# A change to a kernel

A Trainium2 kernel in raw Bass. Each change is traced through the code before it is run; then its result is given, and at the end why.

## The inputs

From the reference program:

~~~python
D_MODEL = 1024
BATCH = 1
SEQ = 512
DEPTH = 2
MIX_WIDTH = D_MODEL
SGU_CHUNK = 128
SGU_WIDTH = MIX_WIDTH // 2
SGU_GROUPS = 4
SGU_GROUP_DIM = SGU_WIDTH // SGU_GROUPS
ATT_WIDTH = MIX_WIDTH - SGU_WIDTH
ATT_HEAD_DIM = 64
ATT_HEADS = ATT_WIDTH // ATT_HEAD_DIM
IDX_HEADS = 4
IDX_HEAD_DIM = 64
TOPK_MAX = 256
ROPE_THETA = 500000.0
ROPE_FRACTION = 4
D_FF = 2816
Q_BLOCK = 128
RMS_EPS = 1e-6
N_MOD = 9
OFF_SGU_U = 0
OFF_SGU_V = OFF_SGU_U + SGU_WIDTH
OFF_Q = OFF_SGU_V + SGU_WIDTH
OFF_K = OFF_Q + ATT_WIDTH
OFF_V = OFF_K + ATT_WIDTH
OFF_IQ = OFF_V + ATT_WIDTH
OFF_IK = OFF_IQ + IDX_HEADS * IDX_HEAD_DIM
OFF_IW = OFF_IK + IDX_HEAD_DIM
PROJ_WIDTH = OFF_IW + IDX_HEADS
DEPTH_2 = 1
MEM_LEN = 256
HEAD_DIM = 64
LRU_WIDTH = D_MODEL // 2
LRU_BLOCKS = 8
LRU_BLOCK_W = LRU_WIDTH // LRU_BLOCKS
CONV_W = 4
LRU_C = 8.0
MOBA_HEADS = 4
MOBA_WIDTH = MOBA_HEADS * HEAD_DIM
MOBA_BLOCK = 256
MOBA_TOPK = 3
Q_CHUNK = 128
MEM_HEADS = 4
MEM_WIDTH = MEM_HEADS * HEAD_DIM
def setup_inputs(seed=0):
    out = dict(first_inputs(seed))
    for name, value in second_inputs(seed + 1).items():
        if name != "x":
            out[name + "_2"] = value
    return out
def setup_inputs(seed=0):
    import zlib
    import numpy as np
    out = dict(_drawn_inputs(seed))
    spreads = {}
    factors = {'ada_b': 2.798,
     'norm_ffn1': 8.0,
     'norm_mix': 5.538,
     'sgu_b': 8.0,
     'norm_ffn2': 8.0,
     'ffn1_norm_2': 6.474,
     'mix_norm_2': 4.797,
     'mem_norm_2': 8.0,
     'lru_conv_b_2': 10.167,
     'lru_a_b_2': 64.0,
     'lru_x_b_2': 45.988,
     'moba_q_norm_2': 27.766,
     'moba_k_norm_2': 24.904,
     'mem_q_norm_2': 8.0,
     'mem_k_norm_2': 8.0,
     'ffn2_norm_2': 21.596}
    for name, (base, spread) in spreads.items():
        noise = np.random.default_rng([zlib.crc32(name.encode()), seed]).standard_normal(out[name].shape)
        drawn = base * np.exp(spread * noise) if base else spread * noise
        out[name] = __import__('jax').numpy.asarray(drawn.astype(out[name].dtype))
    for name, factor in factors.items():
        out[name] = (out[name] * factor).astype(out[name].dtype)
    return out
~~~

## The kernel

This version passes the check below. Parts that the changes do not touch are left out, as marked.

~~~python
import numpy as np
import concourse.bass as bass
from concourse import mybir
from concourse.alu_op_type import AluOpType as ALU
F32 = mybir.dt.float32
F32R = mybir.dt.float32r
I32 = mybir.dt.int32
ACT = mybir.ActivationFunctionType
AX = mybir.AxisListType
P = 128
D = 1024
T = 512
# ... lines 13 to 29 left out
HD = 64
HEADS = 8
# ... lines 32 to 61 left out
def memory(nc):
# ... lines 63 to 86 left out
    m.other = [at(f"other{j}", 96 * K + j * UNIT_A * 4 + spare, [2, T]) for j in range(2)]
    m.lowA = [at(f"lowA{j}", 120 * K + j * UNIT_A * 4 + spare, [2, T], F32R) for j in range(2)]
    m.lowB = [at(f"lowB{j}", 144 * K + j * UNIT_A * 4 + spare, [2, T], F32R) for j in range(2)]
    m.hs = m.other[0]
    m.rx = m.other[0]
    m.nf = m.other[1]
# ... lines 93 to 113 left out
    m.ix = at("ix", g, [3, T])
    m.ixH = at("ixH", g, [3, T], F32R)
    m.rl = at("rl", g + 6 * K, [2, T])
    m.full = at("full", 80 * K, [4, T])
# ... lines 118 to 167 left out
    m.sp = small("sp", [6, 4])
# ... lines 169 to 178 left out
def sp_units(sp, m, s, src, u0, n, size):
    with sp.Fori(0, n // 2) as i:
        for j in range(2):
            sp.wait_ge(s.low, u0 + 2 * i + j + 1)
            sp.dma_start(m.wraw[:, j, 0:size], src(2 * i + j)).then_inc(s.full[j], 16)
def sp_unit(sp, m, s, src, u, size):
    sp.wait_ge(s.low, u + 1)
    sp.dma_start(m.wraw[:, u % 2, 0:size], src).then_inc(s.full[u % 2], 16)
# ... lines 187 to 192 left out
def act_high(act, nc, m, s, u, j, pair, size):
    act.wait_ge(s.full[j], 16 * (pair + 1))
# ... lines 195 to 206 left out
def pe_tiles(pe, nc, m, s, u, slot, banks, right, rows, waits=None, by_row=False):
    pe.wait_ge(s.low, u + 3)
    order = [(k, j) for k in range(rows) for j in range(2)] if by_row else [(k, j) for j in range(2) for k in range(rows)]
    for n, (k, j) in enumerate(order):
# ... lines 211 to 217 left out
def pe_rows(pe, nc, m, s, u, left, outs):
    pe.wait_ge(s.low, u + 3)
    for tt, out in enumerate(outs):
# ... lines 221 to 309 left out
class Ffn:
    def __init__(self, n, u0, y0, norm, after, ahead):
        self.n, self.u0, self.y0, self.norm, self.after, self.ahead = n, u0, y0, norm, after, ahead
# ... lines 313 to 369 left out
        for u, n, f, after in ((self.u0, IN_A, self.f0, UNIT_A), (self.ub, IN_B, self.f0 + FT_A, UNIT_B)):
# ... lines 371 to 418 left out
    def sp(self, sp, m, s, w_in, w_a, w_b, mod=None):
        def pairs(u, src, n):
            with sp.Fori(0, n) as i:
                for g in range(2):
                    for j in range(2):
                        sp.wait_ge(s.low, u + 4 * i + 2 * g + j + 1)
                        sp.dma_start(m.wraw[:, j, 0:UNIT], src(4 * i + 2 * g + j)).then_inc(s.full[j], 16)
# ... lines 426 to 449 left out
def dve_update(dve, nc, m, s, u, gate, after=None):
# ... lines 451 to 489 left out
class Attention:
# ... lines 491 to 497 left out
    def of(self, n):
        q, k, mask, tiles = self.head(n % HEADS, n // HEADS)
        return q, k, mask, tiles * P, tiles
    def pe(self, pe, nc, m, s):
        def scores(n):
            q, k, _, w, _ = self.of(n)
# ... lines 504 to 507 left out
        def turn(n):
            _, _, _, w, tiles = self.of(n)
# ... lines 510 to 512 left out
            for b in range(tiles):
                mm = nc.tensor.transpose(m.bank[5 + n % 3][:, b * P:(b + 1) * P], m.p[:, n % 3, b * P:(b + 1) * P], m.ident)
            mm.then_inc(s.tr, 1)
        def product(n):
            i, h = n // HEADS, n % HEADS
            _, _, _, w, tiles = self.of(n)
# ... lines 519 to 521 left out
            for b in range(tiles):
                mm = nc.tensor.matmul(m.bank[i % 2][:, h * HD:(h + 1) * HD], m.pT[:, n % 3, b * P:(b + 1) * P],
                                      self.value(h, b), start=(b == 0), stop=(b == tiles - 1))
# ... lines 525 to 534 left out
    def dve(self, dve, nc, m, s, premask=None):
        def mask(n):
            q, k, mask, w, _ = self.of(n)
# ... lines 538 to 545 left out
        def copy(n):
            w = self.of(n)[3]
# ... lines 548 to 571 left out
    def act(self, act, nc, m, s):
        def exponential(n):
            w = self.of(n)[3]
# ... lines 575 to 596 left out
class Projections:
# ... lines 598 to 601 left out
    def banks(self, pe, s, n):
        if n >= 2:
            pe.wait_ge(s.ev, self.ev0 + 2 * n - 2)
# ... lines 605 to 613 left out
    def take(self, act, nc, s, n, outs, func=ACT.Copy):
        act_next(act, nc, self.m, s, self.u0 + n, UNIT)
        for j, (out, bank) in enumerate(outs):
            act.wait_ge(s.mm, 4 + 2 * (self.u0 + n) + j + 1)
            nc.scalar.activation(out, bank, func).then_inc(s.ev, 1)
# ... lines 619 to 624 left out
class Mix1:
    def __init__(self, m, u0, y0, norm, after):
        self.m, self.u0, self.y0, self.norm, self.after = m, u0, y0, norm, after
# ... lines 628 to 634 left out
    def pe(self, pe, nc, m, s):
        u0 = self.u0
        proj = Projections(m, u0, 0, self.norm.a)
        h, tiles, rows = proj.h, (lambda n: proj.pe_tiles(pe, nc, s, n)), (lambda n: proj.pe_rows(pe, nc, s, n))
        pe.wait_ge(s.mod_taken, 6)
        proj.pe_tiles(pe, nc, s, 0, lambda k: proj.pe_first(pe, s, k))
        tiles(1)
        pe.wait_ge(s.ev, 2)
# ... lines 643 to 648 left out
        pe.wait_ge(s.rope, 3)
        for n, (i, hh) in enumerate(self.index):
# ... lines 651 to 657 left out
        tiles(4)
        tiles(5)
# ... lines 660 to 667 left out
        for n in range(6, 10):
            tiles(n)
        rows(10)
        rows(11)
        pe.wait_ge(s.ev, 24)
        pe.wait_ge(s.ao, 4)
        pe.wait_ge(s.parts, 8)
        self.attention.pe(pe, nc, m, s)
        pe_mixed_out(pe, nc, m, s, u0 + MIX1_PROJ, self.y0)
    def act_parts(self, act, nc, m, s, n):
        for j in range(4):
            act.wait_ge(s.rope, 3 + 4 * n + j + 1)
            nc.scalar.activation((m.qH, m.kH)[n][:, j], m.full[:, j], ACT.Copy).then_inc(s.hparts, 1)
    def pool_parts(self, pool, nc, m, s):
        for n, (high, low) in enumerate(((m.qH, m.lowA), (m.kH, m.lowB))):
            for j in range(4):
                pool.wait_ge(s.hparts, 4 * n + j + 1)
                nc.gpsimd.tensor_tensor(low[j // 2][:, j % 2], m.full[:, j], f(high[:, j]), ALU.subtract).then_inc(s.parts, 1)
    def act(self, act, nc, m, s):
        u0 = self.u0
        proj = Projections(m, u0, 0, self.norm.a)
        cols = lambda n, t, c, func=ACT.Copy: proj.cols(act, nc, s, n, t, c, func)
        rows = lambda n, t, c, func=ACT.Copy: proj.rows(act, nc, s, n, t, c, func)
        proj.take(act, nc, s, 0, [(m.ix[:, 2], m.bank[0][:]), (m.rl[:, 0], m.bank[1][:])])
        cols(1, m.ix, 0)
        rows(2, m.va, 0, ACT.Gelu)
        rows(3, m.va, 1, ACT.Gelu)
        act.wait_ge(s.wtd, 1)
        for n, (i, hh) in enumerate(self.index):
            act.wait_ge(s.lg, n + 1)
            if n >= 2:
                act.wait_ge(s.lacc, n - 1)
            w = (i + 1) * P
            nc.scalar.activation(m.rl[:, n % 2, 0:w], m.bank[4 + n % 4][:, 0:w], ACT.Relu).then_inc(s.relu, 1)
        cols(4, m.u, 0, ACT.Gelu)
        cols(5, m.u, 1, ACT.Gelu)
        cols(6, m.q, 0)
        cols(7, m.q, 1)
        cols(8, m.k, 0)
        cols(9, m.k, 1)
        rows(10, m.v, 0)
        self.act_parts(act, nc, m, s, 0)
        rows(11, m.v, 1)
        self.act_parts(act, nc, m, s, 1)
        self.attention.act(act, nc, m, s)
        act_mixed_out(act, nc, m, s, u0 + MIX1_PROJ, self.after)
    def dve(self, dve, nc, m, s, gate):
        def rotate(x, other, out):
            dve.drain()
            nc.vector.tensor_tensor(m.ra[:], x, m.cos[:], ALU.mult)
            nc.vector.tensor_tensor(m.rb[:], other, m.sin[:], ALU.mult)
            dve.drain()
            return nc.vector.tensor_tensor(out, m.ra[:], m.rb[:], ALU.add)
        dve.wait_ge(s.swap[0], 16 * 8)
        for j in (2, 0, 1):
            rotate(m.ix[:, j], m.other[j // 2][:, j % 2], m.ra[:])
            dve_split(dve, nc, m.ra[:], m.ixH[:, j], m.lowB[j // 2][:, j % 2]).then_inc(s.rope, 1)
        dve.wait_ge(s.wt, 1)
        nc.vector.tensor_copy(m.wi[:], m.bank[7][:, 0:IDX_HEADS * TT]).then_inc(s.wtd, 1)
        score = [m.masks[:, ALIBI_AT[i]:ALIBI_AT[i] + (i + 1) * P] for i in range(TT)]
        for n, (i, hh) in enumerate(self.index):
            dve.wait_ge(s.relu, n + 1)
            w = m.wi[:, 4 * i + hh:4 * i + hh + 1]
            dve.drain()
            if hh == 0:
                nc.vector.tensor_scalar(score[i], m.rl[:, n % 2, 0:(i + 1) * P], w, None, ALU.mult).then_inc(s.lacc, 1)
            else:
                nc.vector.scalar_tensor_tensor(out=score[i], in0=m.rl[:, n % 2, 0:(i + 1) * P], scalar=w, in1=score[i],
                                               op0=ALU.mult, op1=ALU.add).then_inc(s.lacc, 1)
            if hh == IDX_HEADS - 1:
                dve.drain()
                diagonal = score[i][:, i * P:(i + 1) * P]
                nc.vector.tensor_tensor(diagonal, diagonal, m.tri, ALU.min)
        for i in range(1, TT):
            for _ in range(TOPK // 8):
                dve.drain()
                nc.vector.max(m.m8[:], score[i])
                dve.drain()
                nc.vector.match_replace(score[i], m.m8[:], score[i], TAKEN)
            dve.drain()
            nc.vector.tensor_scalar(score[i], score[i], (BELOW + TAKEN) / 2, NEG, ALU.is_gt, ALU.mult)
        dve.wait_ge(s.ev, 12)
        for g in range(4):
            dve.wait_ge(s.sgu, g + 1)
            dve.drain()
# ... lines 753 to 763 stand in the diff
    SUMS = (6, 7, 0, 1, 2, 3, 4, 5)
    CHAIN = 8
    def __init__(self, m, u0, y0, norm, after):
        self.m, self.u0, self.y0, self.norm, self.after = m, u0, y0, norm, after
        def head(h, i):
            m = self.m
            if h < 4:
                return ((pair(m.qH, h, i * P, P), low_pair(m.lowA, h, i * P, P)),
                        (pair(m.qH, h + 4, 0, (i + 1) * P), low_pair(m.lowA, h + 4, 0, (i + 1) * P)),
                        m.mdh[:, h % 2, 0:(i + 1) * P], i + 1)
            return ((pair(m.cqH, h - 4, i * P, P), pair(m.lowB[0], h - 4, i * P, P)),
                    (pair(m.memkH, h - 4, 0, 256), pair(m.memkL, h - 4, 0, 256)), m.none[:], 2)
        def value(h, b):
            return self.m.mv[:, b, h * HD:(h + 1) * HD] if h < 4 else self.m.memv[:, b, (h - 4) * HD:(h - 3) * HD]
        self.attention = Attention(head, value)
    def chain(self, r):
        m = self.m
        x = m.q[:, r] if r < 4 else (m.cq[:, r - 4] if r < 6 else m.memk[:, r - 6])
        return x, (4 if r < 6 else 2), (8 * r if r < 7 else 52)
    def normalized(self, r):
        return self.m.nf[:, r % 2, 0:self.chain(r)[1] * P]
    def act_spread(self, act, nc, m, s, r):
        _, tiles, at = self.chain(r)
        if r == 0:
            act.wait_ge(s.hn, 1)
        if r >= 2:
            act.wait_ge(s.hx, r - 1)
        nc.scalar.activation(m.rx[:, r % 2, 0:tiles * P].rearrange("p (t e) -> p t e", e=HD),
                             m.hr[:, at:at + 2 * tiles].unsqueeze(2).to_broadcast([P, 2 * tiles, HD]), ACT.Copy)\
            .then_inc(s.rxd, 1)
    def act_high(self, act, nc, m, s, r):
        act.wait_ge(s.hq, r + 1)
        nc.scalar.activation(self.parts(r)[0], self.normalized(r), ACT.Copy).then_inc(s.hparts, 1)
    def pool_parts(self, pool, nc, m, s):
        for r in range(self.CHAIN):
            high, low = self.parts(r)
            pool.wait_ge(s.hparts, r + 1)
            nc.gpsimd.tensor_tensor(low, self.normalized(r), f(high), ALU.subtract).then_inc(s.parts, 1)
    def parts(self, r):
        m = self.m
        if r < 4:
            return m.qH[:, r], m.lowA[r // 2][:, r % 2]
        return (m.cqH[:, r - 4], m.lowB[0][:, r - 4]) if r < 6 else (m.memkH[:, r - 6], m.memkL[:, r - 6])
    def pe(self, pe, nc, m, s):
        proj = Projections(m, self.u0, 4, self.norm.a)
        proj.pe_tiles(pe, nc, s, 0, lambda k: proj.pe_first(pe, s, k))
        def head_sums(at):
            for n in (at, at + 1):
                _, tiles, col = self.chain(self.SUMS[n])
                pe.wait_ge(s.hsq, n + 1)
                for tt in range(tiles):
                    mm = nc.tensor.matmul(m.bank[4][:, col + 2 * tt:col + 2 * tt + 2], m.hs[:, n % 2, tt * P:(tt + 1) * P],
                                          m.sel, start=True, stop=True)
                mm.then_inc(s.hss, 1)
        def spread(r):
            pe.wait_ge(s.rxd, r + 1)
            if r >= 3:
                pe.wait_ge(s.hq, r - 2)
            for tt in range(self.chain(r)[1]):
                mm = nc.tensor.transpose(m.bank[5 + r % 3][:, tt * P:(tt + 1) * P], m.rx[:, r % 2, tt * P:(tt + 1) * P],
                                         m.ident)
            mm.then_inc(s.hx, 1)
        proj.pe_tiles(pe, nc, s, 1)
        head_sums(0)
        proj.pe_tiles(pe, nc, s, 2)
        proj.pe_tiles(pe, nc, s, 3)
        head_sums(2)
        proj.pe_tiles(pe, nc, s, 4)
        head_sums(4)
        pe.wait_ge(s.gw, 16)
        for n in range(8):
            pe.wait_ge(s.xb, n % 4 + 1)
            if n >= 3:
                pe.wait_ge(s.sgm, n - 2)
            nc.tensor.matmul(m.bank[5 + n % 3][:], m.gatew[:, n // 4, n % 4], m.xb[:, n % 4], start=True, stop=True)\
                .then_inc(s.ga, 1)
        proj.pe_tiles(pe, nc, s, 5)
        head_sums(6)
        proj.pe_tiles(pe, nc, s, 6)
        pe.wait_ge(s.sgm, 8)
# ... lines 844 to 849 left out
        pe.wait_ge(s.ev, 20)
        self.attention.pe(pe, nc, m, s)
        pe_mixed_out(pe, nc, m, s, self.u0 + MIX2_PROJ, self.y0)
    def act(self, act, nc, m, s):
        proj = Projections(m, self.u0, 4, self.norm.a)
        ig = self.input_gate
        def squares(at):
            for n in (at, at + 1):
                x, tiles, _ = self.chain(self.SUMS[n])
                if n >= 2:
                    act.wait_ge(s.hss, n - 1)
                nc.scalar.activation(m.hs[:, n % 2, 0:tiles * P], x, ACT.Square).then_inc(s.hsq, 1)
# ... lines 862 to 865 left out
        act.wait_ge(s.ev, 10)
        squares(2)
        proj.cols(act, nc, s, 3, m.q, 1)
        act.wait_ge(s.ev, 12)
# ... lines 870 to 876 left out
        act.wait_ge(s.ev, 14)
# ... lines 878 to 910 left out
    def dve(self, dve, nc, m, s):
        vec = lambda at: m.vec[:, at:at + 1]
        for c in range(4):
            dve.wait_ge(s.ev, 4 + c + 1)
# ... lines 915 to 922 left out
            dve.drain()
            dve.wait_ge(s.et, 4 + c + 1)
            nc.vector.tensor_tensor(m.la[:], m.lx[:, c], m.lx[:, c], ALU.mult)
            dve.drain()
            nc.vector.scalar_tensor_tensor(out=m.rg[:, c], in0=m.la[:], scalar=1.0, in1=m.rg[:, c], op0=ALU.add,
                                           op1=ALU.mult).then_inc(s.m2, 1)
            if c == 0:
                dve.wait_ge(s.hss, self.CHAIN)
                nc.vector.tensor_scalar(m.hv[:], m.bank[4][:, 0:56], 1.0 / HD, EPS, ALU.mult, ALU.add).then_inc(s.hvar, 1)
        newton(dve, nc, s.hrt, 1, m.hv[:], m.hr[:], m.ht[:]).then_inc(s.hn, 1)
        def normalize(r):
            x, tiles, _ = self.chain(r)
            if r >= 2:
                dve.wait_ge(s.parts, r - 1)
            dve.wait_ge(s.hx, r + 1)
            nc.vector.scalar_tensor_tensor(out=self.normalized(r), in0=x, scalar=vec(V_GAINS + r // 2),
                                           in1=m.bank[5 + r % 3][:, 0:tiles * P], op0=ALU.mult, op1=ALU.mult)\
                .then_inc(s.hq, 1)
        def recur(c):
            dve.drain()
            nc.vector.tensor_tensor(m.la[:], m.xb[:, c], self.input_gate(c), ALU.mult)
            dve.wait_ge(s.mult, c + 1)
            nc.vector.memset(m.rg[:, c, 0:1], 1.0)
            dve.drain()
            nc.vector.tensor_tensor(m.la[:], m.la[:], m.rg[:, c], ALU.mult)
            dve.drain()
            nc.vector.tensor_tensor_scan(m.lb[:], m.lx[:, c], m.la[:], 0.0, ALU.mult, ALU.add)
            dve.drain()
            dve.wait_ge(s.ev, 14 + c + 1)
            nc.vector.tensor_tensor(m.la[:], m.lb[:], m.gl[:, c], ALU.mult)
            dve_split(dve, nc, m.la[:], m.guH[:, c], m.guL[:, c])
        dve.wait_ge(s.sgm, 8)
        recur(0)
        normalize(0)
        normalize(1)
        recur(1)
        normalize(2)
        normalize(3)
        recur(2)
        recur(3)
        for r in range(4, self.CHAIN):
            normalize(r)
        def mask_ready(n):
            if n % HEADS < 4:
                dve.wait_ge(s.mkd, n // HEADS * 4 + n % HEADS + 1)
        self.attention.dve(dve, nc, m, s, mask_ready)
        dve_update(dve, nc, m, s, self.u0 + MIX2_PROJ, lambda d: 1.0, self.after)
    def pool_masks(self, pool, nc, m, s):
        for i in range(TT):
            for h in range(4):
                before = HEADS * i + h - 2 if h >= 2 else HEADS * (i - 1) + h + 2
                if h >= 2 or i:
                    pool.wait_ge(s.sm, before + 1)
                else:
                    pool.wait_ge(s.ev, 20)
                w = (i + 1) * P
                nc.gpsimd.tensor_scalar(m.mdh[:, h % 2, 0:w], m.masks[:, ALIBI_AT[i]:ALIBI_AT[i] + w], 4.0 ** -(h + 1), None,
                                        ALU.mult).then_inc(s.mkd, 1)
def dve_decay_rates(dve, nc, m, s):
    lam, (size, e, z, z2, minus, rate) = m.vec[:, V_LAM:V_LAM + 4], [m.sp[:, j] for j in range(6)]
    nc.vector.scalar_tensor_tensor(out=size, in0=lam, scalar=-1.0, in1=lam, op0=ALU.mult, op1=ALU.max).then_inc(s.lam, 1)
    dve.wait_ge(s.elam, 1)
    nc.vector.tensor_scalar(z, e, 2.0, None, ALU.add)
    dve.drain()
    nc.vector.reciprocal(z, z)
    dve.drain()
    nc.vector.tensor_tensor(z, z, e, ALU.mult)
    dve.drain()
    nc.vector.tensor_tensor(z2, z, z, ALU.mult)
    nc.vector.memset(rate, 1.0 / 17)
    for n in range(15, 0, -2):
        dve.drain()
        nc.vector.tensor_tensor(rate, rate, z2, ALU.mult)
        dve.drain()
        nc.vector.tensor_scalar(rate, rate, 1.0 / n, None, ALU.add)
    nc.vector.tensor_scalar(size, lam, -1.0, 0.0, ALU.mult, ALU.max)
    dve.drain()
    nc.vector.scalar_tensor_tensor(out=rate, in0=rate, scalar=2.0, in1=z, op0=ALU.mult, op1=ALU.mult)
    dve.drain()
    nc.vector.tensor_tensor(rate, rate, size, ALU.add)
# ... lines 1003 to 1016 stand in the diff
    for q in range(OUT_UNITS):
        pe.wait_ge(s.y, y0 + 2 * q + 2)
        pe_tiles(pe, nc, m, s, u + q, q % 2, [m.bank[4 + 2 * (q % 2)][:], m.bank[5 + 2 * (q % 2)][:]], cat, KD)
def act_mixed_out(act, nc, m, s, u, after):
    for q in range(OUT_UNITS):
        act_next(act, nc, m, s, u + q, UNIT)
        after.act_square(act, nc, m, s, 2 * q)
        after.act_square(act, nc, m, s, 2 * q + 1)
def signals(nc, tag, first):
    s = Signals()
    s.all = []
    def new(name):
        s.all.append(nc.alloc_semaphore(f"{tag}_{name}"))
        return s.all[-1]
    s.full = [new("full0"), new("full1")]
    s.high = new("high")
    s.low = new("low")
    s.mm = new("mm")
    s.silu = new("silu")
    s.ufree = new("ufree")
    s.gu = new("gu")
    s.y = new("y")
    s.sq = new("sq")
    s.acc = new("acc")
    s.ss = new("ss")
    s.var = new("var")
    s.rt = new("rt")
    s.dg = new("dg")
    s.spread = new("spread")
    s.tt = new("tt")
    s.hh = new("hh")
    s.hl = new("hl")
    s.ev = new("ev")
    s.sm = new("sm")
    s.sc = new("sc")
    s.ex = new("ex")
    s.pc = new("pc")
    s.tr = new("tr")
    s.av = new("av")
    s.on = new("on")
    s.bt = new("bt")
    s.cl = new("cl")
    s.hparts = new("hparts")
    s.parts = new("parts")
    s.ch = new("ch")
    if first:
        s.swap = [new("swap0"), new("swap1"), new("swap2")]
        s.clear = new("clear")
        s.mod_full = [new("mod_full0"), new("mod_full1")]
        s.mod_used = new("mod_used")
        s.mod_mm = new("mod_mm")
        s.mod_taken = new("mod_taken")
        s.par = new("par")
        s.rope = new("rope")
        s.lg = new("lg")
        s.relu = new("relu")
        s.wt = new("wt")
        s.wtd = new("wtd")
        s.lacc = new("lacc")
        s.sgw = new("sgw")
        s.sgu = new("sgu")
        s.ao = new("ao")
    else:
        s.vec = new("vec")
        s.dist = new("dist")
        s.gw = new("gw")
        s.mem = new("mem")
        s.lam = new("lam")
        s.elam = new("elam")
        s.c8 = new("c8")
        s.none = new("none")
        s.xb = new("xb")
        s.ga = new("ga")
        s.sgm = new("sgm")
        s.et = new("et")
        s.m2 = new("m2")
        s.mult = new("mult")
        s.hsq = new("hsq")
        s.hss = new("hss")
        s.hvar = new("hvar")
# ... lines 1097 to 1127 left out
            sp.wait_ge(s.cx, 16)
        @block.vector
        def _(dve):
            nc.vector.memset(m.ones[:], 1.0)
            nc.vector.memset(m.zero[:], 0.0)
            nc.vector.memset(m.halfpi[:], float(np.pi / 2)).then_inc(s.ms, 1)
            dve.wait_ge(s.ld, 32)
            nc.vector.tensor_copy(m.warm[:], m.ident)
            nc.vector.tensor_copy(m.ang[:], m.pos[:])
            dve.drain()
            nc.vector.tensor_scalar(m.ang[:], m.ang[:], m.freq, None, ALU.mult)
            dve.drain()
            nc.vector.tensor_scalar(m.turn[:], m.ang[:], float(1 / (2 * np.pi)), MAGIC, ALU.mult, ALU.add)
            dve.drain()
            nc.vector.tensor_scalar(m.turn[:], m.turn[:], -MAGIC, None, ALU.add)
            for part in TWO_PI_PARTS:
                dve.drain()
                nc.vector.scalar_tensor_tensor(out=m.ang[:], in0=m.turn[:], scalar=-part, in1=m.ang[:], op0=ALU.mult, op1=ALU.add)
            dve.drain()
            nc.vector.tensor_scalar(m.ang[:], m.ang[:], 3.1415925, -3.1415925, ALU.min, ALU.max)
            dve.drain()
            nc.vector.scalar_tensor_tensor(out=m.turn[:], in0=m.ang[:], scalar=-1.0, in1=m.ang[:], op0=ALU.mult, op1=ALU.max)\
                .then_inc(s.ang, 1)
            dve.wait_ge(s.sil, 1)
            dve.wait_ge(s.bias, 16)
            for c in range(2):
                for k in range(KD):
                    dve.drain()
                    if k % 4 == 0:
                        dve.wait_ge(s.big[2 * c + k // 4], 16)
                    last = mod_add(nc, m, m.mod_big[:, 2 * c + k // 4, k % 4], k)
                last.then_inc(s.sum, 1)
                dve.wait_ge(s.red, c + 1)
                at = (N_MOD - 2 + c) * KD
                nc.vector.tensor_tensor(m.mod[:, at + 2 * KD:at + 3 * KD], m.bank[6][:, 8:8 + KD], m.mod_b[:, at:at + KD], ALU.add)
        @block.tensor
        def _(pe):
            for c in range(2):
                pe.wait_ge(s.sum, c + 1)
                mod_reduce(nc, m, 6).then_inc(s.red, 1)
        @block.scalar
        def _(act):
            act.wait_ge(s.c, 16)
            nc.scalar.activation(m.csil[:], m.csil[:], ACT.Silu).then_inc(s.sil, 1)
            act.wait_ge(s.ms, 1)
            act.wait_ge(s.ang, 1)
            nc.scalar.activation(m.sin[:], m.ang[:], ACT.Sin)
            nc.scalar.activation(m.cos[:], m.turn[:], ACT.Sin, scale=-1.0, bias=m.halfpi[:])
def layer_block(nc, m, s, a, l):
    norms = [Norm(0, 0), Norm(1, 1, y0=KD, warm=BETWEEN), Norm(2, 2, y0=2 * KD, warm=BETWEEN)]
    ffn1 = Ffn(0, L_FFN1, 0, norms[0], norms[1], UNIT)
    mix = Mix1(m, L_MIX, 2 * KD, norms[1], norms[2])
    ffn2 = Ffn(1, L_FFN2, 3 * KD, norms[2], None, 0)
    mod1, mod2 = Modulation(a["ada_w"][l], 0, 3), Modulation(a["ada_w"][l], 6, None)
    hH, hL = (lambda k: m.hH[:, k]), (lambda k: m.hL[:, k])
    shift = lambda chunk: (lambda k: m.mod[:, chunk * KD + k:chunk * KD + k + 1])
    scale = lambda k: m.A[:, k:k + 1]
    gate = lambda d: m.gate[:, d:d + 1]
    def dve_scale_of(dve, n):
        dve.drain()
        at = (3 * n + 1) * KD
        nc.vector.scalar_tensor_tensor(out=m.A[:], in0=m.mod[:, at:at + KD], scalar=1.0, in1=m.gains[:, n * KD:(n + 1) * KD],
                                       op0=ALU.add, op1=ALU.mult)
        dve.drain()
    with nc.Block() as block:
        @block.sync
        def _(sp):
            w_in = lambda g: (lambda i: a["ffn_in"][(2 * l + g) * IN_UNITS + i])
            w_a = lambda g: (lambda i: a["ffn_out_a"][(2 * l + g) * OUT_UNITS + i])
            w_b = lambda g: (lambda i: a["ffn_out_b"][(2 * l + g) * OUT_UNITS + i])
            sp.dma_start(m.mod_b[:], a["ada_b"][l]).then_inc(s.par, 16)
            sp.dma_start(m.gains[:], a["gains"][l]).then_inc(s.par, 16)
            ffn1.sp(sp, m, s, w_in(0), w_a(0), w_b(0), mod1)
            sp_units(sp, m, s, lambda i: a["mix"][l, i], L_MIX, 2, UNIT)
            sp.wait_ge(s.mod_mm, 6)
            sp.dma_start(m.sguT[:], a["sgu_w"][l]).then_inc(s.par, 16)
            sp.dma_start(m.sgub[0:1], a["sgu_b"][l]).then_inc(s.par, 16)
            sp.dma_start(m.masks[:, 0:P], a["causal"]).then_inc(s.par, 16)
            unit = lambda n: sp_unit(sp, m, s, a["mix"][l, n], L_MIX + n, UNIT)
            unit(2)
# ... lines 1208 to 1223 stand in the diff
        def _(pool):
            pool.sem_inc(s.low, 2)
            runs = lambda x: ((x.u0, IN_A, UNIT), (x.ua, OUT_UNITS, UNIT_A), (x.ub, IN_B, UNIT), (x.uc, OUT_UNITS, UNIT_B))
            for run in runs(ffn1):
                pool_low(pool, nc, m, s, *run)
            pool.wait_ge(s.low, L_MIX + 2)
            nc.gpsimd.memset(m.other[0][:], 0.0)
            nc.gpsimd.memset(m.other[1][:], 0.0).then_inc(s.clear, 1)
            pool_low(pool, nc, m, s, L_MIX, 4, UNIT)
            pool.wait_ge(s.par, 80)
            nc.gpsimd.affine_select(out=m.sguT[:], in_=m.sguT[:], pattern=[[0, 4], [1, P]], compare_op=ALU.is_ge, fill=0.0,
                                    base=0, channel_multiplier=-1).then_inc(s.sgw, 1)
            pool_low(pool, nc, m, s, L_MIX + 4, MIX1_PROJ - 4, UNIT)
            mix.pool_parts(pool, nc, m, s)
            pool_low(pool, nc, m, s, L_MIX + MIX1_PROJ, OUT_UNITS, UNIT)
            for run in runs(ffn2):
                pool_low(pool, nc, m, s, *run)
        @block.scalar
        def _(act):
            act.sem_inc(s.silu, 2)
            for d in range(KD):
                norms[0].act_square(act, nc, m, s, d)
            act_high(act, nc, m, s, 0, 0, 0, UNIT)
            act_high(act, nc, m, s, 1, 1, 0, UNIT)
            norms[0].act_sqrt(act, nc, m, s)
            norms[0].act_apply(act, nc, m, s, hH, shift(0))
            ffn1.act(act, nc, m, s)
            norms[1].act_sqrt(act, nc, m, s)
            norms[1].act_apply(act, nc, m, s, hH, shift(3))
            mix.act(act, nc, m, s)
            norms[2].act_sqrt(act, nc, m, s)
            norms[2].act_apply(act, nc, m, s, hH, shift(6))
            ffn2.act(act, nc, m, s)
        @block.vector
        def _(dve):
            dve.sem_inc(s.ufree, 2)
            dve.sem_inc(s.y, 4)
            dve.sem_inc(s.mod_used, MOD_SLOTS)
            nc.vector.tensor_copy(m.mod[:, 0:2 * KD], m.mod[:, N_MOD * KD:(N_MOD + 2) * KD])
            for d in range(KD):
                norms[0].dve_add(dve, nc, m, s, d)
            dve.wait_ge(s.par, 32)
            dve_scale_of(dve, 0)
            norms[0].dve_rsqrt(dve, nc, m, s)
            norms[0].dve_apply(dve, nc, m, s, hH, hL, scale, shift(0))
            ffn1.dve(dve, nc, m, s, gate, mod1, half_gate=2)
            dve_scale_of(dve, 1)
            norms[1].dve_rsqrt(dve, nc, m, s)
            mod1.dve_take(dve, nc, m, s, 5, 0)
            norms[1].dve_apply(dve, nc, m, s, hH, hL, scale, shift(3))
            mix.dve(dve, nc, m, s, lambda d: m.mod[:, 5 * KD + d:5 * KD + d + 1])
            dve_scale_of(dve, 2)
            norms[2].dve_rsqrt(dve, nc, m, s)
            norms[2].dve_apply(dve, nc, m, s, hH, hL, scale, shift(6))
            ffn2.dve(dve, nc, m, s, gate, mod2, half_gate=8)
        @block.tensor
        def _(pe):
            pe.sem_inc(s.mm, 4)
            norms[0].pe_sum(pe, nc, m, s)
            norms[0].pe_spread(pe, nc, m, s)
            ffn1.pe(pe, nc, m, s, mod1)
            norms[1].pe_sum(pe, nc, m, s)
            norms[1].pe_spread(pe, nc, m, s)
            mix.pe(pe, nc, m, s)
            norms[2].pe_sum(pe, nc, m, s)
            norms[2].pe_spread(pe, nc, m, s)
            ffn2.pe(pe, nc, m, s, mod2)
    with nc.Block() as block:
        @block.gpsimd
        def _(pool):
            for x in s.all:
                pool.sem_clear(x)
def second_block(nc, m, s, a):
    norms = [Norm(0, None), Norm(1, 0, tokens=256, src=lambda m: m.mem), Norm(2, 1, y0=0, warm_bank=5),
             Norm(3, 2, y0=2 * KD, warm=BETWEEN),
             Norm(4, 3, y0=3 * KD, warm=BETWEEN)]
    ffn1 = Ffn(0, S_FFN1, KD, norms[2], norms[3], UNIT)
    mix = Mix2(m, S_MIX, 3 * KD, norms[3], norms[4])
    ffn2 = Ffn(1, S_FFN2, 4 * KD, norms[4], None, 0)
    hH, hL = (lambda k: m.hH[:, k]), (lambda k: m.hL[:, k])
# ... lines 1304 to 1306 left out
    half = lambda d: 0.5
    with nc.Block() as block:
# ... lines 1309 to 1345 left out
        def _(act):
# ... lines 1347 to 1362 left out
            for n, t in enumerate((m.memk, m.memv)):
                act_next(act, nc, m, s, n, UNIT)
                for j in range(2):
                    act.wait_ge(s.mm, 4 + 2 * n + j + 1)
                    nc.scalar.activation(t[:, j], m.bank[2 * n + j][:, 0:256], ACT.Copy).then_inc(s.ev, 1)
# ... lines 1368 to 1377 left out
        def _(dve):
# ... lines 1379 to 1393 left out
            for n in (2, 3, 4):
# ... lines 1395 to 1399 left out
                if n == 2:
                    ffn1.dve(dve, nc, m, s, half)
                elif n == 3:
                    mix.dve(dve, nc, m, s)
                else:
                    ffn2.dve(dve, nc, m, s, half)
        @block.tensor
        def _(pe):
# ... lines 1408 to 1417 left out
            pe.wait_ge(s.ev, 4)
# ... lines 1419 to 1468 left out
def constants():
    c = np.zeros((P, C_WIDTH), np.float32)
    c[:, C_IDENT:C_IDENT + P] = np.eye(P)
    half = HD // 8
# ... lines 1473 to 1476 left out
    inv = np.float32(500000.0) ** (-np.arange(0, 2 * half, 2, dtype=np.float32) / np.float32(2 * half))
    for d in range(P):
        if d % HD < 2 * half:
            c[d, C_FREQ] = inv[d % half] * (-1 if d % HD < half else 1)
# ... lines 1481 to 1534 left out
~~~

## The check

Each version is built for the chip and then run in the instruction-level simulator with its race detector on. The run must end, and the outputs must be finite and agree with the reference within bounds. A version can fail by a data race, a semaphore race, a deadlock, NaN or inf, wrong values, a read of memory that it has not written, or a refusal by the build. The simulator fills memory that was never written with NaN and refuses most reads of bytes that still belong to an earlier tile.

## Change 1, to the kernel above

~~~diff
--- before.py
+++ after.py
@@ -753,11 +753,11 @@
             nc.vector.tensor_tensor(m.ra[:], m.u[:, g], m.bank[4 + g][:], ALU.mult).then_inc(s.ao, 1)
             dve_split(dve, nc, m.ra[:], m.guH[:, g], m.guL[:, g])
         for n, x in enumerate((m.q, m.k)):
-            dve.wait_ge(s.swap[1 + n], 16 * 8)
+            dve.wait_ge(s.swap[1 + n], 16 * (4 if n else 8))
             for j in range(4):
                 if n:
                     dve.wait_ge(s.parts, j + 1)
-                rotate(x[:, j], m.other[j // 2][:, j % 2], m.full[:, j]).then_inc(s.rope, 1)
+                rotate(x[:, j], m.u[:, j] if n else m.other[j // 2][:, j % 2], m.full[:, j]).then_inc(s.rope, 1)
         self.attention.dve(dve, nc, m, s)
         dve_update(dve, nc, m, s, self.u0 + MIX1_PROJ, gate, self.after)
 class Mix2:
@@ -1003,14 +1003,14 @@
     dve.drain()
     nc.vector.tensor_scalar(minus, rate, -8.0, None, ALU.mult)
     nc.vector.tensor_scalar(rate, rate, 8.0, None, ALU.mult).then_inc(s.c8, 1)
-def sp_swap(sp, m, x, tiles, sem):
+def sp_swap(sp, others, x, tiles, sem):
     half = HD // 8
     for lo in (0, HD):
         for e in range(2):
             to, of = lo + half * e, lo + half * (1 - e)
-            for j in range(2):
-                n = min(tiles - 2 * j, 2)
-                sp.dma_start(m.other[j][to:to + half, 0:n], x[of:of + half, 2 * j:2 * j + n]).then_inc(sem, 16)
+            for j, other in enumerate(others):
+                n = min(tiles - 2 * j, tiles // len(others) + tiles % 2)
+                sp.dma_start(other[to:to + half, 0:n], x[of:of + half, 2 * j:2 * j + n]).then_inc(sem, 16)
 def pe_mixed_out(pe, nc, m, s, u, y0):
     pe.wait_ge(s.cl, TT)
     cat = lambda k: (m.guH[:, k], m.guL[:, k])
@@ -1208,16 +1208,16 @@
             unit(3)
             sp.wait_ge(s.ev, 4)
             sp.wait_ge(s.clear, 1)
-            sp_swap(sp, m, m.ix, 3, s.swap[0])
+            sp_swap(sp, m.other, m.ix, 3, s.swap[0])
             sp_units(sp, m, s, lambda i: a["mix"][l, 4 + i], L_MIX + 4, 6, UNIT)
             sp.wait_ge(s.ev, 16)
             sp.wait_ge(s.rope, 3)
-            sp_swap(sp, m, m.q, 4, s.swap[1])
+            sp_swap(sp, m.other, m.q, 4, s.swap[1])
             unit(10)
+            sp.wait_ge(s.ev, 20)
+            sp.wait_ge(s.ao, 4)
+            sp_swap(sp, [m.u], m.k, 4, s.swap[2])
             unit(11)
-            sp.wait_ge(s.ev, 20)
-            sp.wait_ge(s.rope, 7)
-            sp_swap(sp, m, m.k, 4, s.swap[2])
             sp_units(sp, m, s, lambda i: a["mix"][l, MIX1_PROJ + i], L_MIX + MIX1_PROJ, OUT_UNITS, UNIT)
             ffn2.sp(sp, m, s, w_in(1), w_a(1), w_b(1), mod2)
         @block.gpsimd
~~~

### Trace

1. The diff, in order.
   - `Mix1.dve` rotation loop: the wait on `s.swap[2]` drops from 128 to 64. For k the swapped operand becomes `m.u[:, j]` instead of `m.other[j // 2][:, j % 2]`.
   - `sp_swap`: takes a list `others` instead of `m`; the DMA count per call becomes 4 times the list length, and `n` has a new formula.
   - `layer_block` sync queue: the calls for `m.ix` and `m.q` pass `m.other`. The k swap now targets `[m.u]`, waits on `s.ao` 4 instead of `s.rope` 7, and stands with its `s.ev` 20 wait between `unit(10)` and `unit(11)`.

2. Does the new `n` keep the old shapes? For `m.ix`, tiles=3 and two buffers: `3 // 2 + 3 % 2` = 2, so j=0 gives min(3,2)=2 and j=1 gives min(1,2)=1. For `m.q`, tiles=4: 2 and 2. For `m.k`, one buffer: `4 // 1 + 0` = 4, min(4,4)=4, so one DMA covers tiles 0:4. Shapes agree with the slices of x.

3. Semaphore totals. The q swap issues 2·2·2 = 8 DMAs, 128 in all, matching `16 * 8` for n=0. The k swap issues 2·2·1 = 4 DMAs, 64 in all, matching `16 * 4`. Both wait for the complete total of their own semaphore, which is the condition the Trainium skill's page "DMA: Bandwidth & Descriptors" gives for all data having landed.

4. Contents of `m.u` outside the swapped rows. `half` is 8, so the DMAs write rows 0-15 and 64-79. `m.other` held zeros elsewhere through the pool memsets; `m.u` holds Gelu results elsewhere. Does this leak into k? The product is `other * m.sin`. `constants()` sets `C_FREQ` only where `d % HD < 2 * half`, that is rows 0-15 and 64-79. Other rows have a frequency left at its initial zero, so `m.ang` is 0 there, the MAGIC rounding gives 0, and `Sin` of 0 should be 0. A finite Gelu value times 0 adds nothing. Both 64-row halves are covered by the two values of `lo`.

5. Is `m.u` free when the DMA writes? Its readers are `nc.vector.tensor_tensor(m.ra[:], m.u[:, g], ...).then_inc(s.ao, 1)` for g = 0..3; `s.ao` reaches 4 only as the fourth completes. Its writers, `cols(4, m.u, 0, ...)` and `cols(5, m.u, 1, ...)`, come before units 8 and 9 on the ScalarE queue and are covered by `s.ev` 20. The removed `s.rope` 7 wait protected `m.other` from q's rotation, which the k swap no longer touches. The address of `m.u` is in a left-out line, so an overlap with `m.full` cannot be judged.

6. Counting `s.ev`: `take` adds one per output, and each unit has two outputs, as `pe.wait_ge(s.ev, self.ev0 + 2 * n - 2)` and `pe.wait_ge(s.ev, 24)` after twelve units confirm. Unit n leaves `s.ev` at 2n+2. So 20 means that units 0..9 have been evicted, unit 9 (`cols(9, m.k, 1)`) included.

7. What does the eviction of unit 9 need? `take` begins with `act_next(act, nc, self.m, s, self.u0 + n, UNIT)` and only then performs the two activations that raise `s.ev`. The body of `act_next` is left out, but its lookahead can be derived. ScalarE starts the layer with `act_high(..., 0, 0, 0, UNIT)` and `act_high(..., 1, 1, 0, UNIT)`, two units before any `act_next`. Thereafter there is one conversion per unit up to the mixer, whose `take` calls one `act_next` per unit. The weight ring has two slots: `m.wraw[:, u % 2]`, and `sp_unit` waits `s.low` ≥ u+1, which with the initial `pool.sem_inc(s.low, 2)` means unit u-2 is through. With two converted ahead and one conversion per turn, `act_next(u)` converts unit u+2, and `act_high` begins with `act.wait_ge(s.full[j], 16 * (pair + 1))`.

8. Does that lookahead fit the old queue? Before the first swap, SP issues units 0-1, `unit(2)`, `unit(3)`, then waits `s.ev` 4. That value needs units 0 and 1 evicted, so `act_next` for 0 and 1 needs units 2 and 3: both issued. Next SP issues units 4..9 and waits `s.ev` 16, which needs `act_next(7)`, hence unit 9: issued. Then `unit(10)`, `unit(11)` and `s.ev` 20, which needs `act_next(9)`, hence unit 11: issued. Each wait is exactly satisfiable.

9. The new queue: units 4..9, `s.ev` 16, q swap, `unit(10)`, then `sp.wait_ge(s.ev, 20)`. By hand on ScalarE:
   - unit 8: `act_next` consumes unit 10, which is loaded; the activations bring `s.ev` to 18.
   - unit 9: `act_next` wants unit 11 in `m.wraw` and waits on its `s.full` increment before the activations for 19 and 20.
   - `unit(11)` stands behind `sp.wait_ge(s.ev, 20)`.

   SP waits for ScalarE's eviction of unit 9; ScalarE waits for SP's load of unit 11. No other line issues that load.

10. Can another increment open the wait? `s.full[j]` for unit 11 uses slot 1, last raised by unit 9 to one step less than wanted; later units are further down the same SP queue. `s.ev` is raised by ScalarE's own later activations, behind the stalled instruction. DVE could still finish the four gating steps, since these need only `s.ev` 12 and `s.sgu`, so `s.ao` is no obstacle. The ring closes on `s.ev` and `s.full[1]` alone.

11. Weighing: data and counts for the swap are consistent, and the `m.u` overwrite is ordered by `s.ao`. The queue move produces a cycle independent of timing, resting on the two-unit lookahead inferred for `act_next`, with which every old wait fits exactly. The forecast is a hang: SP at `s.ev` 20 with the value at 18, ScalarE at the load of unit 11.

Verdict before the run: it deadlocks (chance of passing: 6 in 100).

### Result

The version deadlocked.

~~~text
DeadlockException: Deadlock detected!
simulate(): machine quiescent with 6 timeline(s) still parked — deadlock:
  Core 0: ACT waits for SP, SP waits for ACT.
  The program has branches, so an instruction said to be still to come may never run.
  Core 0: ACT is stuck at I-1609 (EventSemaphore, just before kernel.py:196): l_full1 (Sem114) is 320 and must be >= 336. SP I-321 (DMACopy, kernel.py:425) adds 16 on each pass of its loop, and SP is stuck in that loop at I-798; 17 more instructions would add to it.
  Core 0: SP is stuck at I-798 (EventSemaphore, just before kernel.py:1013): l_ev (Sem132) is 18 and must be >= 20. ACT I-1514 (Activation, kernel.py:618) adds 1 on each pass of its loop, and ACT is stuck in that loop at I-1609; 23 more instructions would add to it.
  Core 0: PE is stuck at I-5339 (EventSemaphore, just before kernel.py:204): l_ev (Sem132) is 18 and must be >= 20. ACT I-1514 (Activation, kernel.py:618) adds 1 on each pass of its loop, and ACT is stuck in that loop at I-1609; 23 more instructions would add to it.
  Core 0: DVE is stuck at I-2780 (EventSemaphore, just before kernel.py:717): l_swap2 (Sem147) is 0 and must be >= 64. SP I-799 (DMACopy, kernel.py:1013) would add 16, but comes 1 instruction after I-798, where SP is stuck; 3 more instructions would add to it.
  Core 0: PL is stuck at I-1185 (TensorTensor, kernel.py:191): l_high (Sem115) is 41 and must be >= 42. ACT I-1307 (Activation, kernel.py:196) adds 1 on each pass of its loop, and ACT is stuck in that loop at I-1609; 47 more instructions would add to it.
~~~

## Trying a fix

Step 9 found it: ACT holds `l_full1` at 320 of 336 for unit 11, and SP holds `l_ev` at 18 of 20 ahead of that load. The repair must issue `unit(11)` before SP's `s.ev` 20 wait, leaving the swap's waits intact.

~~~diff
--- before.py
+++ after.py
@@ -1215,8 +1215,8 @@
             sp_swap(sp, m.other, m.q, 4, s.swap[1])
             unit(10)
+            unit(11)
             sp.wait_ge(s.ev, 20)
             sp.wait_ge(s.ao, 4)
             sp_swap(sp, [m.u], m.k, 4, s.swap[2])
-            unit(11)
             sp_units(sp, m, s, lambda i: a["mix"][l, MIX1_PROJ + i], L_MIX + MIX1_PROJ, OUT_UNITS, UNIT)
             ffn2.sp(sp, m, s, w_in(1), w_a(1), w_b(1), mod2)
~~~

Loading unit 11 first lets ScalarE raise `s.ev` to 20, as in the passing order. `s.ao` 4 needs only earlier units, and the k swap keeps four DMAs against a wait of 64. The remaining risk is hidden storage: `m.u` now lives until k's rotation, and its address is left out, so an overlap with `m.full`, `m.qH` or a low part could surface as a race or wrong values. Chance of passing: 80 in 100.

The patched version passed the check.

The run confirms that the unit 11 load ahead of the wait frees ScalarE, and that `m.u` as swap target raised no race or wrong value in simulation; the patched version was not run on a chip. The patch cures the fault by removing the cycle. It gives up only the place of the k swap ahead of `unit(11)` on SP's queue. The forecast's overlap with left-out addresses was a guess, and it did not show.

## Why change 1 failed

The deciding rule comes from the code: a queue that issues the loads and waits for an eviction must already have issued the load that the eviction's own turn consumes before it raises `s.ev`, here two units ahead. The earlier queue protected this by issuing `unit(11)` before its `s.ev` 20 wait.

A chip would be expected to hang too (not run): the waits are real instructions, and the Trainium skill's page "Debugging Trainium Hangs" lists an unsatisfiable set of semaphore waits as a cause of hangs.

The trace in hindsight. The forecast of the trace was right. Steps 7 and 9 decided it: the two-unit lookahead, then the turn for unit 9.

Step 7 inferred the left-out body of `act_next`, and the message bears it out. DVE's wait for `l_swap2` at 64 agrees with the total in step 3. DVE being parked there, after the four `s.ao` steps, bears out step 10.

The patched version keeps `m.u` as swap target, so in simulation the doubts of steps 4 and 5 about its contents and the unseen address caused no failure.

To carry over. When a load is moved behind a semaphore wait on the queue that issues it, work out which loads the awaited engine consumes before it raises that semaphore, lookahead included, and check that each is issued ahead of the wait.
